# A change to a kernel

A Trainium2 kernel in raw Bass. Each change is traced through the code before it is run; then its result is given, and at the end why.

## The inputs

From the reference program:

~~~python
D_MODEL = 1024
BATCH = 1
SEQ = 1024
DEPTH = 1
DEC_BATCH = 8
DEC_SEQ = 1
PAST_LEN = 512
PAGE_SIZE = 128
HEAD_DIM = 64
DIL_GROUPS = ((128, 1), (512, 4), (2048, 16))
HEADS_PER_GROUP = 4
N_ATTN_HEADS = HEADS_PER_GROUP * len(DIL_GROUPS)
ATTN_W = N_ATTN_HEADS * HEAD_DIM
ATTN_OUT_W = HEADS_PER_GROUP * HEAD_DIM
STRIDE_STEPS = 128
CHUNK = 128
SG_GROUPS = 4
SG_GROUP_W = 128
SG_W = SG_GROUPS * SG_GROUP_W
D_FF = -(-8 * D_MODEL // (3 * 256)) * 256
IN_W = 3 * ATTN_W + 2 * SG_W + 2 * D_MODEL
EPS = 1e-6
SCALE = HEAD_DIM ** -0.5
NEG = -1e30
kernel_name = 'gated_dilated_attn_gmlp_decoder_step'
_drawn_inputs = setup_inputs
def setup_inputs(seed: int = 0) -> dict:
    key = jax.random.key(seed)
    ks = jax.random.split(key, 24)
    f32 = jnp.float32
    def nrm(k, shape, scale):
        return jax.random.normal(k, shape, f32) * scale
    def gain(k, shape):
        return 1.0 + 0.05 * jax.random.normal(k, shape, f32)
    cache_len = [min(w, PAST_LEN) for (w, _) in DIL_GROUPS]
    return {
        'x_prompt': nrm(ks[0], (BATCH, SEQ, D_MODEL), 1.0),
        'x_sample': nrm(ks[1], (DEC_BATCH, DEC_SEQ, D_MODEL), 1.0),
        'cache_win0': nrm(ks[2], (DEPTH, DEC_BATCH, cache_len[0], 2, HEADS_PER_GROUP, HEAD_DIM), 1.0),
        'cache_win1': nrm(ks[3], (DEPTH, DEC_BATCH, cache_len[1], 2, HEADS_PER_GROUP, HEAD_DIM), 1.0),
        'cache_win2': nrm(ks[4], (DEPTH, DEC_BATCH, cache_len[2], 2, HEADS_PER_GROUP, HEAD_DIM), 1.0),
        'g_mix_pre': gain(ks[5], (DEPTH, D_MODEL)),
        'g_mix_post': gain(ks[6], (DEPTH, D_MODEL)),
        'g_ffn_pre': gain(ks[7], (DEPTH, D_MODEL)),
        'g_ffn_post': gain(ks[8], (DEPTH, D_MODEL)),
        'w_in': nrm(ks[9], (DEPTH, D_MODEL, IN_W), D_MODEL ** -0.5),
        'ln_v_g': gain(ks[10], (DEPTH, SG_W)),
        'ln_v_b': nrm(ks[11], (DEPTH, SG_W), 0.02),
        'w_sg': nrm(ks[12], (DEPTH, SG_GROUPS, CHUNK, CHUNK), 0.5 * CHUNK ** -0.5),
        'b_sg': 1.0 + nrm(ks[13], (DEPTH, SG_GROUPS, CHUNK), 0.1),
        'w_proj_attn': nrm(ks[14], (DEPTH, ATTN_OUT_W, D_MODEL), ATTN_OUT_W ** -0.5),
        'w_proj_sg': nrm(ks[15], (DEPTH, SG_W, D_MODEL), SG_W ** -0.5),
        'w_out': nrm(ks[16], (DEPTH, D_MODEL, D_MODEL), D_MODEL ** -0.5),
        'w_gate': nrm(ks[17], (DEPTH, D_MODEL, D_FF), D_MODEL ** -0.5),
        'w_up': nrm(ks[18], (DEPTH, D_MODEL, D_FF), D_MODEL ** -0.5),
        'w_down': nrm(ks[19], (DEPTH, D_FF, D_MODEL), D_FF ** -0.5),
    }
def setup_inputs(seed=0):
    import zlib
    import numpy as np
    out = dict(_drawn_inputs(seed))
    spreads = {}
    factors = {'ln_v_b': 2.759}
    for name, (base, spread) in spreads.items():
        noise = np.random.default_rng([zlib.crc32(name.encode()), seed]).standard_normal(out[name].shape)
        drawn = base * np.exp(spread * noise) if base else spread * noise
        out[name] = __import__('jax').numpy.asarray(drawn.astype(out[name].dtype))
    for name, factor in factors.items():
        out[name] = (out[name] * factor).astype(out[name].dtype)
    return out
~~~

## The kernel

This version passes the check below. Parts that the changes do not touch are left out, as marked.

~~~python
from contextlib import ExitStack
import concourse.bass as bass
from concourse import mybir
ALU = mybir.AluOpType
ACT = mybir.ActivationFunctionType
F32 = mybir.dt.float32
F32R = mybir.dt.float32r
BF16 = mybir.dt.bfloat16
I32 = mybir.dt.int32
P = 128
D = 1024
KD = D // P
# ... lines 13 to 74 left out
def build(nc, A, O):
    ctx = ExitStack()
    sem = lambda name: ctx.enter_context(nc.semaphore(name))
# ... lines 78 to 91 left out
    with ctx:
# ... lines 93 to 131 left out
        prT, _o = at("prT", [P, 2, 6, P], F32, _o)
# ... lines 133 to 184 left out
        bank = [nc.alloc_psum_tensor(f"bank{i}", [P, 512], F32) for i in range(3)]
        psA = nc.alloc_psum_tensor("psA", [P, 512], F32)
        psB = nc.alloc_psum_tensor("psB", [P, 512], F32)
        psC = nc.alloc_psum_tensor("psC", [P, 512], F32)
        psT = [nc.alloc_psum_tensor(f"psT{i}", [P, 512], F32) for i in range(2)]
        psR = [psA, psB]
        psK = psT + psR
        psX = [psT, psR]
        psY = [bank, [psA, psB, psC]]
        psZ = [psT, psR]
# ... lines 195 to 215 left out
        at_s, at_m, at_p, at_t0, at_t1, at_c0, at_c1, at_pv, at_o, at_gu = [sem("at_" + s) for s in (
# ... lines 217 to 249 left out
        def _(sp):
# ... lines 251 to 280 left out
            def store_kv(pair):
                sp.wait_ge(kv_c[0], 5 * (pair + 1))
                sp.wait_ge(kv_c[1], 5 * (pair + 1))
                for g, name in enumerate(("kv_prompt_g0", "kv_prompt_g1", "kv_prompt_g2")):
                    for kv in range(2):
# ... lines 286 to 290 left out
                        for half in ((0, 1) if g == 2 else (1,)):
                            for r in range(4):
                                tile = (8 * g if kv else 4 * (g - 1)) + (4 * half if kv or g == 2 else 0) + r
                                first = 512 * half if g == 2 else 0
# ... lines 295 to 372 left out
        def _(pe):
# ... lines 374 to 424 left out
            for g in range(4):
                ins = turn(psT[0][:, P * g:P * g + P], wsg[:, g, :])
# ... lines 427 to 432 left out
            def kv_turns(pair):
                for tg in range(3):
                    pe.wait_ge(free[tg], M0[f"qkv{pair}"] + 10)
                tiles = [vT[:, 0, P * t:P * t + P] for t in range(8)]
                for g in (1, 2):
                    tiles += [vT[:, g, 512 * hh + r:512 * hh + 512:4] for hh in range(2) for r in range(4)]
                lots = [tiles[4 * a:4 * a + 4] for a in range(6)]
                keys = [qk[:, 4, 256 * r + 128:256 * r + 256] for r in range(4)]
                keys += [qk[:, 5, 256 * r + 128 * hh:256 * r + 128 * hh + 128] for hh in range(2) for r in range(4)]
                keys.append(qk[:, 3, SEQ - P:SEQ])
                lots += [keys[4 * a:4 * a + 4] for a in range(4)]
                for a, lot in enumerate(lots):
                    if a == 2 and pair == 0:
                        pe.wait_ge(ln_o, 9)
                    if a >= 4:
                        pe.wait_ge(kv_c[a % 2], 5 * pair + a // 2 - 1)
                    for b, src in enumerate(lot):
                        ins = turn(psK[a % 4][:, P * b:P * b + P], src)
                    ins.then_inc(kv_t, 1)
            def ln_turn(c):
                n = P if c < 8 else NS
                pe.wait_ge(ln_v, c + 1)
                if c == 0:
                    pe.wait_ge(ws_c, 1)
                for g in range(4):
                    ins = turn(psT[0][0:n, P * g:P * g + P], vc[:, g, 0:n])
                ins.then_inc(ln_t, 1)
            def ln_mixing(c):
                if c == 0:
                    pe.wait_ge(ws_c, 1)
                if c < 8:
                    pe.wait_ge(ln_n, c + 1)
                    if c:
                        pe.wait_ge(ln_o, c)
                    for g in range(4):
                        ins = mm(psA[:, P * g:P * g + P], vt[:, P * g:P * g + P], wsT[:, g, :], start=True, stop=True)
                else:
                    pe.wait_ge(ln_w, 1)
                    pe.wait_ge(ln_o, 8)
                    for g in range(4):
                        ins = turn(psA[:, P * g:P * g + NS], vw[:, P * g:P * g + P])
                ins.then_inc(ln_mix, 1)
            for j in range(9):
                u, m = U0["qkv0"] + j, M0["qkv0"] + j
                def after(b, tg, j=j):
                    if tg == 0:
                        ln_turn(j)
                    if tg == 2:
                        ln_mixing(j)
                unit(u, m, u % 2, 8, h_hi, h_lo, after=after)
            kv_turns(0)
            pe.wait_ge(ln_lo, 9)
            with pe.Fori(0, 2) as i:
                for j in range(2):
                    unit(U0["pb"] + 2 * i + j, M0["pb"] + 4 * i + 2 * j, (U0["pb"] + j) % 2, 4, ob_hi, ob_lo)
            def attention(pair, U, M):
                def scores(T):
                    r, hh, w = T // 2, T % 2, P * (T % 2 + 1)
                    N = 16 * pair + 2 * T
                    if N >= 2:
                        pe.wait_ge(at_m, N)
                        pe.wait_ge(at_o, N - 2)
                    own = slice(P * T, P * T + P)
                    near = slice(max(P * T - P, 0), P * T + P)
                    n0 = near.stop - near.start
                    for e in range(2):
                        hd = slice(HD * e, HD * e + HD)
                        mm(psS[e][0][:, 256 - n0:256], qk[hd, 0, own], qk[hd, 3, near], start=True, stop=True)
                    for g in (1, 2):
                        for e in range(2):
                            hd = slice(HD * e, HD * e + HD)
                            ins = mm(psS[e][1][:, w * (g - 1):w * g], qk[hd, g, own], qk[hd, 3 + g, 256 * r:256 * r + w],
                                     start=True, stop=True)
                            if g == 2:
                                ins.then_inc(at_s, 1)
                def blocks(T):
                    return ([0] if T else []) + [1] + ([2, 3, 4, 5] if T % 2 else [2, 3])
                def turns(T, e):
                    N, nb = 16 * pair + 2 * T + e, blocks(T)
                    half = len(nb) // 2
# ... lines 513 to 520 stand in the diff
                        if a == half - 1:
                            ins.then_inc(at_t0, 1)
                    ins.then_inc(at_t1, 1)
                def pv(T, e):
                    r, hh, N = T // 2, T % 2, 16 * pair + 2 * T + e
# ... lines 526 to 531 stand in the diff
                    far = [vtok[:, 8 * g + 4 * q + r, hd] for g in (1, 2) for q in range(hh + 1)]
                    b = 0
                    for kind, values in enumerate((near, far)):
                        for a, v in enumerate(values):
                            ins = mm(psS[e][0][:, 256 + HD * kind:256 + HD * kind + HD], prT[:, e, b, :], v,
                                     start=(a == 0), stop=(a == len(values) - 1))
                            b += 1
                    ins.then_inc(at_pv, 1)
                def gates(c0):
                    for c in range(c0, c0 + 3):
                        q, k = c // KD, c % KD
                        if k == 0:
                            if q % 3 == 0:
                                pe.wait_ge(w_lo_s, U + q // 3 + 1)
                            pe.wait_ge(free[q % 3], M + q // 3 + 1)
                            pe.wait_ge(free[(q - 2) % 3], M + (q - 2) // 3 + 2)
                        ins = product3(gbank[q % 2], (U + q // 3) % 2, slice(P * k, P * k + P), h_hi, h_lo, k, q % 3,
                                       k == 0, k == KD - 1)
                        if k == KD - 1:
                            ins.then_inc(full[q % 3], 1)
                pe.wait_ge(kv_c[0], 5 * (pair + 1))
                pe.wait_ge(kv_c[1], 5 * (pair + 1))
                pe.wait_ge(free[2], M + 1)
                scores(0)
                for T in range(8):
                    gates(12 * T)
                    if T < 7:
                        scores(T + 1)
                    gates(12 * T + 3)
                    turns(T, 0)
                    gates(12 * T + 6)
                    turns(T, 1)
                    gates(12 * T + 9)
                    pv(T, 0)
                    pv(T, 1)
                for tg in range(3):
                    pe.wait_ge(free[tg], M + 5)
            def merge_near(pair):
                pe.wait_ge(at_o, 16 * pair + 16)
                if pair:
                    pe.wait_ge(s_nc, 5)
                for t in range(8):
                    ins = turn(psT[t // 4][:, P * (t % 4):P * (t % 4) + P], ob[:, 0, t, :])
                    if t % 4 == 3:
                        ins.then_inc(mg_t, 1)
                for t in range(8):
                    ins = turn(psR[t // 4][0:4, P * (t % 4):P * (t % 4) + P], st_at[:, 0, t, :])
                    if t % 4 == 3:
                        ins.then_inc(mg_t, 1)
            def merge_place(pair):
                pe.wait_ge(mg_a, 2 * pair + 2)
                pe.wait_ge(mg_d, 2 * pair + 2)
                for t in range(8):
                    first = 512 * (t % 2) + t // 2
                    ins = turn(psC[:, 4 * t:4 * t + 4], srow[:, first:512 * (t % 2) + 512:4])
                ins.then_inc(mg_p, 1)
                for t in range(8):
                    first = 512 * (t % 2) + t // 2
                    ins = turn(psT[t // 4][:, P * (t % 4):P * (t % 4) + P], o0T[:, first:512 * (t % 2) + 512:4])
                ins.then_inc(mg_p, 1)
            def merge_out(pair):
                pe.wait_ge(mg_w, pair + 1)
                for hh in range(2):
                    for r in range(4):
                        ins = turn(psR[hh][:, P * r:P * r + P], ob[:, 1, 2 * r + hh, :])
                    ins.then_inc(mg_o, 1)
            def merge_step(pair, j, tg):
                if (j, tg) == (0, 1):
                    merge_near(pair)
                elif (j, tg) == (1, 0):
                    merge_place(pair)
                elif (j, tg) == (2, 1):
                    merge_out(pair)
            attention(0, U0["gb0"], M0["gb0"])
            for j in range(9):
                u = U0["qkv1"] + j
                unit(u, M0["qkv1"] + j, u % 2, 8, h_hi, h_lo, after=lambda b, tg, j=j: merge_step(0, j, tg))
            pe.wait_ge(mg_done, 2)
            kv_turns(1)
            attention(1, U0["gb1"], M0["gb1"])
            def sample_step(j, tg):
                if j == 0 and tg == 0:
                    pe.wait_ge(at_o, 32)
                    for g in range(GROUPS):
                        for p in range(2):
# ... lines 617 to 620 left out
                            ins = turn(psT[g // 2][0:NS, c:c + P], sqkv[:, p, g, :])
# ... lines 622 to 690 left out
            def f_turn(g, k):
# ... lines 692 to 695 left out
                for i in range(3):
                    rows = rows_of(3 * g + i)
                    ins = turn(psT[k % 2][:, P * i:P * i + rows], tb[g][i][0:rows, P * k:P * k + P])
# ... lines 699 to 818 left out
        def by4(ps, n=P):
            return ps.rearrange("p (k n) -> p k n", k=4)[:, :, 0:n]
        @block.scalar
        def _(act):
            fn = nc.scalar.activation
            act.dma_start(g_pre[:], A["g_mix_pre"][0:1, :].broadcast_to([P, D])).then_inc(gpre_in, 16)
            def split(u, par, m_used):
# ... lines 826 to 828 left out
                fn(w_hi[par][:], w_raw[par][:], ACT.Copy).then_inc(w_hi_s, 1)
            def split_in(u0, per, i, j, m_used):
# ... lines 831 to 839 left out
                fn(w_hi[par][:], w_raw[par][:], ACT.Copy).then_inc(w_hi_s, 1)
# ... lines 841 to 846 left out
            def x_high(t):
                n = P if t < 8 else NS
                act.wait_ge(x_t, t + 1)
                for a in range(2):
                    fn(h_hi[:, 4 * a:4 * a + 4, P * t:P * t + n], by4(psX[t % 2][a][:, :], n), ACT.Copy).then_inc(x_hi, 1)
            def first_copies(tg, js=(0, 1)):
                for j in js:
                    act.wait_ge(full[tg], j + 1)
                    fn(uv[:, j, tgc[tg]], bank[(2 * tg + j) % 3][:, 0:TG], ACT.Copy).then_inc(free[tg], 1)
# ... lines 856 to 877 left out
            first_copies(2, [1])
            split_in(0, 2, 0, 1, 2)
            act.wait_ge(gains_t, 1)
            fn(gains[:], psC[:, 0:KD], ACT.Copy).then_inc(gains_s, 1)
            act.wait_ge(ws_t, 1)
            fn(wsT[:, :, :].rearrange("p g t -> p (g t)"), psT[0][:, :], ACT.Copy).then_inc(ws_c, 1)
            with act.Fori(1, 4) as i:
                for j in range(2):
                    for tg in range(3):
                        act.wait_ge(full[tg], 2 * i + j + 1)
                        fn(uv[:, 2 * i + j, tgc[tg]], bank[tg][:, 0:TG], ACT.Copy).then_inc(free[tg], 1)
                    split_in(0, 2, i, j, 2 * i + j + 1)
            def qkv_copy(pair, j, tg):
                act.wait_ge(full[tg], M0[f"qkv{pair}"] + j + 1)
                src = bank[tg][:, 0:TG]
                n = TG // 4 if tg < 2 else (SEQ - 2 * TG) // 4
                last = []
                if j in (0, 3):
                    a = fn(qk[:, j, TG * tg:TG * tg + 4 * n], src[:, 0:4 * n], ACT.Copy)
                elif j < 6:
                    out = qk[:, j, 0:SEQ].rearrange("p (r i) -> p r i", r=4)[:, :, TG // 4 * tg:TG // 4 * tg + n]
                    a = fn(out, src[:, 0:4 * n].rearrange("p (i r) -> p r i", r=4), ACT.Copy)
                else:
                    a = fn(vT[:, j - 6, TG * tg:TG * tg + 4 * n], src[:, 0:4 * n], ACT.Copy)
                if tg == 2:
                    a.then_inc(act_s, 1)
                    a = fn(sqkv[:, pair, j, :], src[:, 4 * n:TG], ACT.Copy)
                    act.wait_ge(act_s, 9 * pair + j + 1)
                a.then_inc(free[tg], 1)
            def kv_copy(pair):
                for a in range(0, 10, 2):
                    act.wait_ge(kv_t, 10 * pair + a + 1)
                    out = vtok[:, 4 * a:4 * a + 4] if a < 6 else kst[:, 4 * (a - 6):4 * (a - 6) + 4]
                    fn(out, by4(psK[a % 4][:, :]), ACT.Copy).then_inc(kv_c[0], 1)
            def gelus(c):
                n = P if c < 8 else NS
                cols = slice(P * c, P * c + n)
                if c:
                    act.wait_ge(ln_t, c)
                fn(vc[:, :, 0:n], uv[:, 4:8, cols], ACT.Gelu_apprx_tanh).then_inc(ln_v, 1)
                fn(uv[:, 0:4, cols], uv[:, 0:4, cols], ACT.Gelu_apprx_tanh).then_inc(ln_u, 1)
            for tg in range(3):
                act.wait_ge(free[tg], M0["qkv0"] + 1)
            gelus(0)
            for j in range(9):
                n = P if j < 8 else NS
                rows = n
                qkv_copy(0, j, 0)
                act.wait_ge(ln_var, j + 1)
                fn(stat[0:rows, 40:41], stat[0:rows, 39:40], ACT.Sqrt).then_inc(ln_sd, 1)
                qkv_copy(0, j, 1)
                if j < 8:
                    gelus(j + 1)
                qkv_copy(0, j, 2)
                act.wait_ge(ln_o, j + 1)
                fn(ob_hi[:, :, P * j:P * j + n], mixt[:, :, 0:n], ACT.Copy).then_inc(ln_hi, 1)
                split_in(U0["qkv0"], 0, 0, j, M0["qkv0"] + j + 1)
            kv_copy(0)
            act.wait_ge(sgv_out, 16)
            with act.Fori(0, 2) as i:
                for j in range(2):
                    for b in range(2):
                        for tg in range(3):
                            m = 4 * i + 2 * j + b
                            act.wait_ge(full[tg], M0["pb"] + m + 1)
                            fn(mb[:, m, tgc[tg]], bank[tg][:, 0:TG], ACT.Copy, scale=0.5).then_inc(free[tg], 1)
                    split_in(U0["pb"], 2, i, j, M0["pb"] + 4 * i + 2 * j + 2)
            def attention(pair, U, M):
                def probs(T, e):
                    N, w = 16 * pair + 2 * T + e, P * (T % 2 + 1)
                    n0 = 256 if T else P
                    act.wait_ge(at_m, N + 1)
                    for kind, cols in enumerate((slice(256 - n0, 256), slice(256, 256 + 2 * w))):
                        ins = fn(pr[:, e, cols], pr[:, e, cols], ACT.Exp, scale=SCALE, bias=st_at[:, kind, T, e:e + 1],
                                 accum_out=st_at[:, kind, T, 2 + e:3 + e])
                    ins.then_inc(at_p, 1)
                def copy0(T, e):
                    N = 16 * pair + 2 * T + e
                    half = ((2 if T else 1) + 2 * (T % 2 + 1)) // 2
                    act.wait_ge(at_t0, N + 1)
# ... lines 958 to 963 stand in the diff
                    act.wait_ge(at_gu, G + 1)
                    fn(gt[:, q % 2, :], gbank[q % 2][:, 0:TG], ACT.Tanh, scale=0.5).then_inc(free[q % 3], 1)
                    if q % 3 == 2:
                        split_in(U, 0, 0, q // 3, m + 1)
                probs(0, 0)
                probs(0, 1)
                for T in range(8):
# ... lines 971 to 981 stand in the diff
                        gate((12 * T + 11) // KD)
            def merge_copy(pair):
                act.wait_ge(mg_t, 4 * pair + 1)
                fn(o0T[:, 0:512], psT[0][:, :], ACT.Copy).then_inc(mg_a, 1)
                act.wait_ge(mg_t, 4 * pair + 3)
                fn(srow[:, 0:512], psA[0:4, :], ACT.Copy).then_inc(mg_a, 1)
            def merge_exp(pair):
                act.wait_ge(mg_r, pair + 1)
                fn(wt[:, 1:3], wt[:, 1:3], ACT.Exp).then_inc(mg_e, 1)
            def merge_back(pair):
                for hh in range(2):
                    act.wait_ge(mg_o, 2 * pair + hh + 1)
                    fn(oaT[:, pair, 512 * hh:512 * hh + 512].rearrange("p (i r) -> p r i", r=4), by4(psR[hh][:, :]), ACT.Copy
                       ).then_inc(mg_done, 1)
            def merge_in(pair, j, tg):
                if (j, tg) == (0, 1):
                    merge_copy(pair)
                elif (j, tg) == (1, 1):
                    merge_exp(pair)
                elif (j, tg) == (2, 1):
                    merge_back(pair)
            attention(0, U0["gb0"], M0["gb0"])
            for j in range(9):
                if j == 6:
                    act.wait_ge(kv_d, 16 * 26)
                for tg in range(3):
                    qkv_copy(1, j, tg)
                    merge_in(0, j, tg)
                split_in(U0["qkv1"], 0, 0, j, M0["qkv1"] + j + 1)
            kv_copy(1)
            attention(1, U0["gb1"], M0["gb1"])
            def oa_high(tg):
                act.wait_ge(mg_done, 4)
                act.wait_ge(s_kq, 24)
                fn(oa_hi[:, :, tgc[tg]], oaT[:, :, tgc[tg]], ACT.Copy).then_inc(oa_h, 1)
            act.wait_ge(kv_d, 16 * 52)
            for j in range(6):
                for tg in range(3):
                    act.wait_ge(full[tg], M0["ga"] + j + 1)
                    fn(ga[:, j, tgc[tg]], bank[tg][:, 0:TG], ACT.Tanh, scale=0.5).then_inc(free[tg], 1)
                    if (j, tg) == (4, 1):
                        act.wait_ge(s_ssr, 1)
                        fn(ssr[:, 0:312], ssr[:, 0:312], ACT.Exp, scale=SCALE, bias=stat[0:32, 53:54],
                           accum_out=stat[0:32, 54:55]).then_inc(s_exp, 1)
                    merge_in(1, j, tg)
                    if (j, tg) == (5, 1):
                        act.wait_ge(s_oa, 2)
                        oa_high(2)
                split_in(U0["ga"], 0, 0, j, M0["ga"] + j + 1)
                if j == 4:
                    oa_high(0)
                    oa_high(1)
            def m_part(k):
                return (ga[:, k // 3] if k < 18 else p67[:, k // 3 - 6])[:, tgc[k % 3]]
            def m_high(k):
                act.wait_ge(m_t, k + 1)
                fn(m_hi[:, k // 3, tgc[k % 3]], m_part(k), ACT.Copy).then_inc(m_h, 1)
            def pa_copy(k):
                act.wait_ge(full[k % 3], M0["pa"] + k // 3 + 1)
                fn(m_part(k), bank[k % 3][:, 0:TG], ACT.Copy).then_inc(free[k % 3], 1)
            for k in range(5):
                m_high(k)
            split_in(U0["pa"], 0, 0, 0, M0["pa"] + 4)
            for k in range(5, 8):
                m_high(k)
            for k in range(18, 24):
                pa_copy(k)
                m_high(k - 10)
            split_in(U0["pa"], 0, 0, 1, M0["pa"] + 8)
            for k in range(14, 18):
                m_high(k)
            for k in range(18, 24):
                j, tg = k // 3 - 6, k % 3
                act.wait_ge(full[tg], M0["gc"] + j + 1)
                if k >= 20:
                    act.wait_ge(ga_s, k - 19)
                fn(gt[:, k % 2, :], bank[tg][:, 0:TG], ACT.Tanh, scale=0.5).then_inc(free[tg], 1)
                if tg == 2:
                    split_in(U0["gc"], 0, 0, j, M0["gc"] + j + 1)
                m_high(k)
# ... lines 1062 to 1068 left out
            def y_first(g, i):
# ... lines 1070 to 1074 left out
                fn(T[0:rows, 0:512], bank[i][0:rows, :], ACT.Copy).then_inc(y_free[0], 1)
# ... lines 1076 to 1091 left out
            def f_scale(g, i):
                t, rows = 3 * g + i, rows_of(3 * g + i)
                act.wait_ge(x1_r, t + 1)
                fn(tb[g][i][0:rows, :], x_rows(t), ACT.Copy, scale=stat[0:rows, 21 + i:22 + i]).then_inc(f_tok, 1)
            def f_high(g, k):
                act.wait_ge(f_t, 8 * g + k + 1)
                fn(f_hi[g][:, k, :], psT[k % 2][:, 0:NG[g]], ACT.Copy, scale=gains[:, k:k + 1]).then_inc(f_h, 1)
# ... lines 1099 to 1103 left out
            def a_high(m, j, tg):
                act.wait_ge(free[tg], m + 2)
                fn(a_hi[:, j, tgf[tg]], sg[:, tgf[tg]], ACT.Copy).then_inc(ff_h, 1)
# ... lines 1107 to 1178 left out
            def split_ff(i, j, m):
# ... lines 1180 to 1182 left out
                fn(w_hi[j % 2][:], w_raw[j % 2][:], ACT.Copy).then_inc(w_hi_s, 1)
# ... lines 1184 to 1204 left out
            def split_down(j):
                act.wait_ge(w_in_s[j], 16 * ((U0["tail"] + 4) // 2 + 1))
                fn(d_hi[j][:], w_raw[j][:], ACT.Copy).then_inc(w_hi_s, 1)
            def at_bank(job):
                return bank[TAIL.index(job) % 3]
            def z_square(t):
                rows = rows_of(t)
                act.wait_ge(z_turn, Z_ORDER.index(t) + 1)
                for a in range(2):
                    c = 24 + 5 * (t % 3) + a
                    fn(y2[0:rows, 4 * a:4 * a + 4, P * (t if t < 8 else 5):P * (t if t < 8 else 5) + P], by4(psZ[t][a][0:rows]), ACT.Square,
# ... lines 1216 to 1239 left out
        def _(dve):
# ... lines 1241 to 1254 left out
            def x_low(t):
                n = P if t < 8 else NS
                for a in range(2):
                    dve.wait_ge(x_hi, 2 * t + a + 1)
                    hi = h_hi[:, 4 * a:4 * a + 4, P * t:P * t + n].bitcast(F32)
                    ins = v.tensor_tensor(h_lo[:, 4 * a:4 * a + 4, P * t:P * t + n], by4(psX[t % 2][a][:, :], n), hi, ALU.subtract)
# ... lines 1261 to 1268 left out
            mean_square(0)
            for t in range(9):
                src, rows = (xin[t], P) if t < 8 else (xins, NS)
                dve.wait_ge(x_sd, t + 1)
                st.link(v.reciprocal(stat[0:rows, 27 + t:28 + t], stat[0:rows, 18 + t:19 + t]))
                if t < 8:
                    mean_square(t + 1)
                if t == 0:
                    dve.wait_ge(gpre_in, 16)
                v.scalar_tensor_tensor(src[0:rows, :], src[0:rows, :], stat[0:rows, 27 + t:28 + t], g_pre[0:rows, :],
                                       ALU.mult, ALU.mult).then_inc(x_h, 1)
                if t:
                    x_low(t - 1)
                if t in (2, 3):
                    lo_split(t - 2, t - 2)
            x_low(8)
            dve.wait_ge(iota_s, 1)
            st.link(v.tensor_single_scalar(iom[:], iot[:], 3, ALU.bitwise_and))
            v.tensor_scalar(m_far[:, 1, :], iom[:], 0.0, NEG, ALU.is_gt, ALU.mult).then_inc(far_s, 1)
            with dve.Fori(0, 4) as i:
                for j in range(2):
                    lo_in(0, 2, i, j)
            def kv_copy(pair):
                if pair:
                    dve.wait_ge(kv_d, 16 * 26)
                for a in range(1, 10, 2):
                    dve.wait_ge(kv_t, 10 * pair + a + 1)
                    n = 1 if a == 9 else 4
                    out = vtok[:, 4 * a:4 * a + 4] if a < 6 else kst[:, 4 * (a - 6):4 * (a - 6) + n]
                    v.tensor_copy(out, by4(psK[a % 4][:, :])[:, 0:n]).then_inc(kv_c[1], 1)
            dve.wait_ge(small_in, 96)
            for c in range(9):
                n = P if c < 8 else NS
                dve.wait_ge(ln_t, c + 1)
                st.link(v.bn_stats(stat[0:n, 30:36], psT[0][0:n, :]))
                st.link(v.bn_aggr(stat[0:n, 36:38], stat[0:n, 30:36]))
                v.tensor_scalar(stat[0:n, 39:40], stat[0:n, 37:38], EPS, None, ALU.add).then_inc(ln_var, 1)
                dve.wait_ge(ln_sd, c + 1)
                st.link(v.reciprocal(stat[0:n, 41:42], stat[0:n, 40:41]))
                if c:
                    dve.wait_ge(ln_mix, c)
                st.link(v.tensor_scalar(vt[0:n, :], psT[0][0:n, :], stat[0:n, 36:37], stat[0:n, 41:42], ALU.subtract, ALU.mult))
                st.link(v.tensor_tensor(vt[0:n, :], vt[0:n, :], lnvg[0:n, :], ALU.mult))
                v.tensor_tensor(vt[0:n, :], vt[0:n, :], lnvb[0:n, :], ALU.add).then_inc(ln_n, 1)
                dve.wait_ge(ln_n, c + 1)
                if c == 8:
                    for g in range(4):
                        st.link(v.tensor_scalar(vw[:, P * g:P * g + P], vt[0:NS, P * g:P * g + P], w00[:, g:g + 1],
                                                w00[:, 4 + g:5 + g], ALU.mult, ALU.add))
                    dve.sem_inc(ln_w, 1)
                dve.wait_ge(ln_mix, c + 1)
                dve.wait_ge(ln_u, c + 1)
                cols = slice(P * c, P * c + n)
                if c < 8:
                    st.link(v.tensor_tensor(mixt[:], by4(psA[:, :]), bsg[:], ALU.add))
                    v.tensor_tensor(mixt[:], mixt[:], uv[:, 0:4, cols], ALU.mult).then_inc(ln_o, 1)
                else:
                    v.tensor_tensor(mixt[:, :, 0:n], by4(psA[:, :], n), uv[:, 0:4, cols], ALU.mult).then_inc(ln_o, 1)
                dve.wait_ge(ln_hi, c + 1)
                v.tensor_tensor(ob_lo[:, :, cols], mixt[:, :, 0:n], ob_hi[:, :, cols].bitcast(F32), ALU.subtract
                                ).then_inc(ln_lo, 1)
                dve.wait_ge(ln_lo, c + 1)
                lo_in(U0["qkv0"], 0, 0, c)
            kv_copy(0)
            with dve.Fori(0, 2) as i:
                for j in range(2):
                    lo_in(U0["pb"], 2, i, j)
            dve.wait_ge(masks_s, 1)
            def attention(pair, U, M):
                def maxima(T, e):
                    N, w, n0 = 16 * pair + 2 * T + e, P * (T % 2 + 1), 256 if T else P
                    dve.wait_ge(at_s, N + 1)
                    if N >= 2:
                        dve.wait_ge(at_t1, N - 1)
                    v.memset(stat[:, 63:64], 0.0)
                    def add_max(out, in0, in1, accum):
                        return v.tensor_tensor_reduce(out, in0, in1, 1.0, NEG, ALU.add, ALU.max, accum)
                    st.mark(add_max(pr[:, e, 256:256 + 2 * w].rearrange("p (g i) -> p g i", g=2),
                                    psS[e][1][:, 0:2 * w].rearrange("p (g i) -> p g i", g=2), m_far[:, :, 256 - w:256],
                                    mx[:, e, 1:2]))
# ... lines 1349 to 1361 stand in the diff
                    v.scalar_tensor_tensor(part, gt[:, q % 2, :], 1.0, part, ALU.add, ALU.mult).then_inc(at_gu, 1)
                    if q % 3 == 2:
                        lo_in(U, 0, 0, q // 3)
                def outputs(T, e):
                    N = 16 * pair + 2 * T + e
                    dve.wait_ge(at_pv, N + 1)
                    v.tensor_copy(ob[:, :, T, HD * e:HD * e + HD], psS[e][0][:, 256:384].rearrange("p (k d) -> p k d", k=2)
                                  ).then_inc(at_o, 1)
                if pair:
                    dve.wait_ge(mg_o, 2)
                maxima(0, 0)
                maxima(0, 1)
                for T in range(8):
                    if T:
                        outputs(T - 1, 0)
                        outputs(T - 1, 1)
                    if T < 7:
# ... lines 1379 to 1390 stand in the diff
                outputs(7, 1)
            def merge_copy(pair):
                dve.wait_ge(mg_t, 4 * pair + 2)
                v.tensor_copy(o0T[:, 512:SEQ], psT[1][:, :]).then_inc(mg_d, 1)
                dve.wait_ge(mg_t, 4 * pair + 4)
                v.tensor_copy(srow[:, 512:SEQ], psB[0:4, :]).then_inc(mg_d, 1)
            def merge_weights(pair):
                dve.wait_ge(mg_p, 2 * pair + 1)
                st.link(v.tensor_copy(sn[:].rearrange("p t c -> p (t c)"), psC[:, 0:32]))
                st.link(v.tensor_tensor(wt[:, 0], sn[:, :, 0:2], st_at[:, 1, :, 0:2], ALU.min))
                st.mark(v.tensor_tensor(wt[:, 1], wt[:, 0], sn[:, :, 0:2], ALU.subtract))
                v.tensor_tensor(wt[:, 2], wt[:, 0], st_at[:, 1, :, 0:2], ALU.subtract).then_inc(mg_r, 1)
            def merge_sum(pair):
                dve.wait_ge(mg_e, pair + 1)
                st.mark(v.tensor_tensor(wt[:, 0], wt[:, 1], sn[:, :, 2:4], ALU.mult))
                st.link(v.tensor_tensor(wt[:, 3], wt[:, 2], st_at[:, 1, :, 2:4], ALU.mult))
                st.link(v.tensor_tensor(wt[:, 0], wt[:, 0], wt[:, 3], ALU.add))
                st.link(v.reciprocal(wt[:, 3], wt[:, 0]))
                st.mark(v.tensor_tensor(wt[:, 1], wt[:, 1], wt[:, 3], ALU.mult))
                st.link(v.tensor_tensor(wt[:, 2], wt[:, 2], wt[:, 3], ALU.mult))
                def spread(kind, t0, n):
                    return wt[:, 1 + kind, t0:t0 + n, :].rearrange("p t e -> p (t e)").unsqueeze(2).broadcast_to([P, 2 * n, HD])
                def heads(x):
                    return x.rearrange("p t (e d) -> p (t e) d", e=2)
                st.mark(v.tensor_tensor(heads(ob[:, 1]), heads(ob[:, 1]), spread(1, 0, 8), ALU.mult))
                dve.wait_ge(mg_p, 2 * pair + 2)
                for a in range(2):
                    ins = v.tensor_tensor(heads(ob[:, 0, 4 * a:4 * a + 4]),
                                          psT[a][:, :].rearrange("p (t d) -> p t d", d=HD), spread(0, 4 * a, 4), ALU.mult)
                    if a == 0:
                        st.mark(ins)
                st.link(ins)
                v.tensor_tensor(ob[:, 1], ob[:, 1], ob[:, 0], ALU.add).then_inc(mg_w, 1)
            attention(0, U0["gb0"], M0["gb0"])
            for j in range(9):
                if j == 0:
                    merge_copy(0)
                    merge_weights(0)
                lo_in(U0["qkv1"], 0, 0, j)
                if j == 0:
                    merge_sum(0)
            kv_copy(1)
            attention(1, U0["gb1"], M0["gb1"])
            dve.wait_ge(kv_d, 16 * 52)
            dve.wait_ge(at_pv, 32)
            st.link(v.memset(qz[:], 0.0))
            for p in range(2):
                for e in range(2):
                    hd = slice(HD * e, HD * e + HD)
                    st.link(v.tensor_copy(qz[hd, p, :, :, e], sqkv[hd, p, 0:3, :]))
            dve.sem_inc(s_qz, 1)
            dve.wait_ge(s_nt, 1)
            for g in range(GROUPS):
                v.tensor_copy(svt[:, g].rearrange("b k c -> b (k c)"), [psA, psB, psC][g][0:NS, :]).then_inc(s_nc, 1)
            v.tensor_copy(qtok[:, 0:2, :].rearrange("b g c -> b (g c)"), psT[0][0:NS, :]).then_inc(s_nc, 1)
            v.tensor_copy(qtok[:, 2, :], psT[1][0:NS, 0:256]).then_inc(s_nc, 1)
            def oa_low(tg):
                dve.wait_ge(oa_h, tg + 1)
                v.tensor_tensor(oa_lo[:, :, tgc[tg]], oaT[:, :, tgc[tg]], oa_hi[:, :, tgc[tg]].bitcast(F32), ALU.subtract
                                ).then_inc(oa_s, 1)
            def k_scores(kk):
                n, g = kk // 3, kk % 3
                ck = CKEYS[g]
                dve.wait_ge(sk_in[kk % 4], 16 * (kk // 4 + 1))
                dve.wait_ge(sq_in[kk % 4], 16 * (kk // 4 + 1))
                if kk >= 2:
                    dve.wait_ge(s_sc, kk - 1)
                v.tensor_tensor(kq[0:ck, kk % 2, :], kraw[0:ck, kk % 4, :], qb[0:ck, kk % 4, :], ALU.mult).then_inc(s_kq, 1)
                dve.wait_ge(s_kq, kk + 1)
                v.tensor_reduce(sst[0:ck, 0, 32 * g + 4 * n:32 * g + 4 * n + 4],
                                kq[0:ck, kk % 2, :].rearrange("p (s d) -> p s d", d=HD), mybir.AxisListType.X, ALU.add
                                ).then_inc(s_sc, 1)
            merge_copy(1)
            merge_weights(1)
            for j in range(6):
                for kk in range(max(8 * j - 8, 0), min(8 * j, 24)):
                    if kk == 2:
                        merge_sum(1)
                    k_scores(kk)
                if j == 4:
# ... lines 1471 to 1552 left out
            def f_low(g, k):
                dve.wait_ge(f_h, 8 * g + k + 1)
                v.scalar_tensor_tensor(f_lo[g][:, k, :], psT[k % 2][:, 0:NG[g]], gains[:, k:k + 1],
# ... lines 1556 to 1722 left out
        def _(pool):
# ... lines 1724 to 1742 left out
            pool.wait_ge(at_pv, 32)
# ... lines 1744 to 1817 left out
~~~

## The check

Each version is built for the chip and then run in the instruction-level simulator with its race detector on. The run must end, and the outputs must be finite and agree with the reference within bounds. A version can fail by a data race, a semaphore race, a deadlock, NaN or inf, wrong values, a read of memory that it has not written, or a refusal by the build. The simulator fills memory that was never written with NaN and refuses most reads of bytes that still belong to an earlier tile. The race detector takes semaphore waits and drains, with what follows from them, as order. Queue order serves between TensorE's matmuls and transposes, except in the row-tile case below; on another engine it does not order a compute instruction's write after an earlier compute instruction's read, whatever the distance. It also counts as data races, when nothing orders them, two engines on one PSUM bank and 32-partition quadrant, reads included; two matmuls from different row tiles of one tiling mode into one bank and quadrant; and two Pool instructions in which different Q7 cores both read or both write the same 16 partitions, the cores being counted from each operand's start partition. A wait on an engine's compute instruction covers its earlier compute instructions. Most reads of SBUF or PSUM bytes last written under another tensor's name are refused, padding included.

## Change 1, to the kernel above

~~~diff
--- before.py
+++ after.py
@@ -513,8 +513,9 @@
                     pe.wait_ge(at_p, N + 1)
                     if N:
                         pe.wait_ge(at_c0, N)
-                        pe.wait_ge(at_c1, N)
                     for a, b in enumerate(nb):
+                        if a == half and N:
+                            pe.wait_ge(at_c1, N)
                         out = psT[a // half if a < 2 * half else 1]
                         c = a % half if a < 2 * half else half
                         ins = turn(out[:, P * c:P * c + P], pr[:, e, P * b:P * b + P])
@@ -526,6 +527,8 @@
                     hd = slice(HD * e, HD * e + HD)
                     pe.wait_ge(at_c0, N + 1)
                     pe.wait_ge(at_c1, N + 1)
+                    if T:
+                        pe.wait_ge(at_o, N - 1)
                     if T < 7:
                         pe.wait_ge(at_m, N + 3)
                     near = [vtok[:, t, hd] for t in ((T - 1, T) if T else (T,))]
@@ -958,6 +961,11 @@
                     if N >= 2:
                         act.wait_ge(at_pv, N - 1)
                     fn(prT[:, e, 0:half, :], by4(psT[0][:, :])[:, 0:half], ACT.Copy).then_inc(at_c0, 1)
+                def copy1(T, e):
+                    N, nb = 16 * pair + 2 * T + e, (2 if T else 1) + 2 * (T % 2 + 1)
+                    half = nb // 2
+                    act.wait_ge(at_t1, N + 1)
+                    fn(prT[:, e, half:nb, :], by4(psT[1][:, :])[:, 0:nb - half], ACT.Copy).then_inc(at_c1, 1)
                 def gate(q):
                     m, G = M + q // 3, 12 * pair + q
                     act.wait_ge(full[q % 3], m + 1)
@@ -971,11 +979,13 @@
                     if T % 2:
                         gate((12 * T + 3) // KD)
                     copy0(T, 0)
+                    copy1(T, 0)
                     if T < 7:
                         probs(T + 1, 0)
                     if T % 2 == 0:
                         gate((12 * T + 7) // KD)
                     copy0(T, 1)
+                    copy1(T, 1)
                     if T < 7:
                         probs(T + 1, 1)
                     if T % 2:
@@ -1349,13 +1359,6 @@
                     st.link(add_max(pr[:, e, 256 - n0:256], psS[e][0][:, 256 - n0:256], m_far[:, 0, 256 - n0:256],
                                     mx[:, e, 0:1]))
                     v.tensor_scalar(st_at[:, :, T, e], mx[:, e, :], -SCALE, None, ALU.mult).then_inc(at_m, 1)
-                def copy1(T, e):
-                    N, nb = 16 * pair + 2 * T + e, (2 if T else 1) + 2 * (T % 2 + 1)
-                    half = nb // 2
-                    dve.wait_ge(at_t1, N + 1)
-                    if N >= 2:
-                        dve.wait_ge(at_pv, N - 1)
-                    v.tensor_copy(prT[:, e, half:nb, :], by4(psT[1][:, :])[:, 0:nb - half]).then_inc(at_c1, 1)
                 def gated(q):
                     part = mb[:, 4 * pair + q // 3, tgc[q % 3]]
                     dve.wait_ge(free[q % 3], M + q // 3 + 2)
@@ -1379,12 +1382,10 @@
                         maxima(T + 1, 0)
                     if T % 2:
                         gated((12 * T + 3) // KD)
-                    copy1(T, 0)
                     if T < 7:
                         maxima(T + 1, 1)
                     if T % 2 == 0:
                         gated((12 * T + 7) // KD)
-                    copy1(T, 1)
                     if T % 2:
                         gated((12 * T + 11) // KD)
                 outputs(7, 0)
~~~

### Trace

1. The hunks, in order.
- PE `turns`: the wait `at_c1 >= N` moves from the top to `a == half`, the first turn into `psT[1]`.
- PE `pv`: new wait `at_o >= N - 1` for T > 0; bank `psS[e][0]`, columns 256:384.
- ACT: new `copy1`, waits on `at_t1`, reads `psT[1]`, writes `prT[:, e, half:nb]`, increments `at_c1`; the `at_pv` wait is not carried over.
- ACT loop: `copy1(T, e)` follows `copy0(T, e)`.
- DVE: `copy1` removed, with its waits `at_t1 >= N + 1` and `at_pv >= N - 1`.
- DVE loop: both calls removed.

2. Banks and counts. T=0: nb=3, half=1; a=0 goes to `psT[0]`, a=1 and a=2 to `psT[1]` columns 0 and 1. T=1: nb=6, half=3. T=2: nb=4, half=2. So a=half is always the first write of `psT[1]`, and it waits `at_c1 >= N`, the copy of N−1. `at_c1` gets one increment per N, 32 in all, now from ACT alone. `copy1` reads 2, 3, 2 blocks of fp32 from PSUM, the same form as `copy0`, and `prT` has 6 slots. Legal and fully written.

3. Does ACT `copy1` overwrite `prT[:, e]` under `pv(N-2)`? `copy0(N)` just before it holds `act.wait_ge(at_pv, N - 1)`, which blocks the ACT queue until `pv(N-2)` has incremented. `half` changes with T, so `copy1(N)` can write slots that `copy0(N-2)` wrote (T=2 writes 2:4, T=1 `copy0` wrote 0:3); `pv(N-2)` waited `at_c0 >= N - 1`, so that is ordered through `at_pv`. For N=0, 1 of pair 1, N=16, 17 ≥ 2 and the wait applies. Closed by that line.

4. What did the removed DVE wait on `at_pv` order? DVE `maxima(T+1, e)` reads `psS[e][0][:, 256-n0:256]` while `pv` writes the same bank. `pv(T, e)` waits `at_m >= N + 3`, i.e. `maxima(T+1, e)` done. Later, `maxima(T+2, e)` waits `at_s`, incremented by `scores(T+2)`, which PE issues after `pv(T, 1)`; a wait on an engine's compute instruction covers its earlier compute instructions. Ordered both ways.

5. `pv(T, e)` against `outputs(T-1, e)`, DVE read of columns 256:384. `outputs(N-2)` is increment N−1 of `at_o`; the new `pe.wait_ge(at_o, N - 1)` matches: T=1, e=0, N=2, needs 1. T=7, e=1, pair 1: N=31, needs 30. For T=0 of pair 1, `scores(0)` with N=16 waits only `at_o >= 14`, but `merge_near(0)` waited `at_o >= 16` earlier on PE. Closed.

6. `scores(T+1)` writes `psS[e][0][:, 0:256]` with N'=2T+2, waiting `at_o >= 2T`: `outputs(T-1, 0)` and `(T-1, 1)` done. `outputs(T, e)` waits `at_pv`, after `scores(T+1)` on PE. `scores(T+2)` waits `at_o >= 2T+2`. Unchanged by the diff and sufficient.

7. `maxima(T+1, e)` rewrites `pr[:, e]`, read by `turns(T, e)`: its own `dve.wait_ge(at_t1, N - 1)` with N=2T+2+e asks 2T+1+e, exactly `turns(T, e)`. That also covers `probs(T, e)` through `at_p`. No reliance on the removed wait.

8. After the loop. PE `merge_near` writes `psT[0]`, `psT[1]` after `at_o >= 16*pair + 16`; `outputs(7, 1)` waits `at_pv`, `pv(7, 1)` waits `at_c0` and `at_c1 >= N + 1`. So the last ACT read of `psT[1]` is complete. `sample_step` uses `at_o >= 32`, the same chain. Before the loop, pair 1's N=16 first turn follows `kv_c` waits of 10, covering the readers of `psK`. Bank conflicts: ACT reads `psT[0]` while PE writes `psT[1]`, different banks; PE's next `psT[0]` write waits `at_c0 >= N`. DVE no longer touches `psT` in attention.

9. Deadlock? T=0: `turns(0,0)` needs `at_p >= 1`; ACT `copy0`, `copy1` need `at_t0`, `at_t1 >= 1`, both from `turns(0,0)`. `probs(1,0)` needs `maxima(1,0)`, which needs `scores(1)` and `at_t1 >= 1`. `turns(0,1)` needs `at_c0`, `at_c1 >= 1`, both ahead of `probs(1,0)` on ACT. `gate(0)` needs `full`, complete at c=7 in `gates(6)`, before `turns(0,1)`. `pv(0,1)` needs `at_m >= 4`: `maxima(1,1)` needs `at_t1 >= 2`, available. For odd T, PE passes `gates(12T+3)` before `turns(T,0)`; `copy1` adds only a wait on the same `turns` call that `copy0` already awaits. `gated` waits on `free` from `gate`, placed before later copies as before. `pv(T)` wait on `at_o`: `outputs(T-1)` needs only `pv(T-1)` and opens DVE's trip T. No cycle. `psS` and `gbank` are defined in left-out lines; the diff does not move their users beyond step 5.

10. Weighing. Each wait removed from DVE is replaced by a printed one. The riskiest new access is ACT's write of `prT[:, e, half:nb]` without its own `at_pv` wait, closed by `act.wait_ge(at_pv, N - 1)` in the preceding `copy0`; next is `pv` over `outputs`, closed by `pe.wait_ge(at_o, N - 1)`. The version should pass.

Verdict before the run: it passes the check (chance of passing: 85 in 100).

### Result

The version passed the check. It also gave the right result on a Trainium2 chip.

## Why change 1 passed

A near version failed with a data race:

~~~text
PsumBankConflict: PSUM bank conflict (core 0): PE WRITE(psA) and the earlier DVE READ(psA) both use PSUM bank 3, partitions 0-31, and nothing orders them: the earlier instruction is DVE instruction #291 and engine PE is only synchronized with DVE instructions through #289.
Prior Instruction I-10321 : DVE TensorCopy wait:S[at_pv]>=13 out=[dt.float32@ob_93_set+768:[[2048, 128], [1024, 2], [1, 64]]] in=[dt.float32@psA_set+256:[[512, 128], [1, 128]]]  update:S[at_out]++1
[cut]
~~~

From that version to this one:

~~~diff
--- before.py
+++ after.py
@@ -528,4 +528,6 @@
                     pe.wait_ge(at_c0, N + 1)
                     pe.wait_ge(at_c1, N + 1)
+                    if T:
+                        pe.wait_ge(at_o, N - 1)
                     if T < 7:
                         pe.wait_ge(at_m, N + 3)
~~~

The exposed place is `pv(T, e)` writing `psS[e][0][:, 256:384]` while DVE `outputs(T-1, e)` may still read that bank. In the kernel before the change, `pe.wait_ge(at_c1, N + 1)` waited on DVE's `copy1(T, e)`, issued after both `outputs(T - 1, ...)` calls, so it covered them. With `copy1` on ACT that cover is gone. For T < 7, `pe.wait_ge(at_m, N + 3)` still waits on `maxima(T+1, e)`, which DVE also issues after them. At T = 7 that wait is skipped, and `scores(7)` asks only `at_o >= 12`, while `outputs(6, 0)` is increment 13.

The message fits: the prior instruction is a DVE copy from `psA` offset 256 into `ob`, waiting `at_pv>=13`, so N = 12, `outputs(6, 0)` of pair 0. The PE write is not named in the shown text, but the code fixes it as `pv(7, 0)`, N = 14: the only line that differs stands in `pv`, and `pv(7, 0)` is the first `pv` write of `psS[0][0]` after that copy. The added `pe.wait_ge(at_o, N - 1)` asks 13, exactly that copy.

The rule, from the message and the check: two engines on one PSUM bank and quadrant need a semaphore order. The Trainium skill, "PSUM — Partial Sum Buffer", states that such a pair raises a collision error and that colliding reads can return wrong data. The near version on a chip: not run.

The trace in hindsight. Step 5 decided it, naming `pe.wait_ge(at_o, N - 1)`; its counts (N=2 needs 1, N=31 needs 30, `at_o >= 14` then 16) hold. It did not show that only T = 7 depends on the line, `at_m >= N + 3` covering earlier trips. Steps 4 to 6 and 9 rested on the left-out definitions of `psS` and `gbank`; the message shows `psS[0][0]` is `psA`. The pass settles step 3's reliance on `act.wait_ge(at_pv, N - 1)` in `copy0` and step 9's cycle search.

To carry over. When an increment moves from one engine to another, list the earlier instructions of the old engine that each wait on that semaphore used to cover, and test them on the last trip, where a guarded wait such as `if T < 7` no longer stands in.
